# One hybrid layer step: gated unit, state-space mixer, convolutional feed-forward

A Trainium2 kernel in Tile, and a series of changes to it. Each change is traced through the code, then its result is given.

The kernel takes 256 prompt tokens and 64 sample tokens through a gated unit, a state-space mixer with short convolutions and a feed-forward block. `slab` loads weights through three-slot tags and splits them into a high and a low `F32R` part; `project` and `chunk_out` then sum three products per block in PSUM, with four slots in `mm` and four in `ms`. The root-mean-square normalisation factors come from `token_sums` or accumulated squares, go through `rsqrt_of` on the vector engine, and are turned into rows by `spread`. Background generators in `bg` are advanced by `tick` between weight parts, so gate, state and norm work is traced among the projections. Tile derives the semaphores from reads and writes; `issue_after` and `high_priority` only steer the order on the queues.

## The inputs

The reference program's inputs, by name, type and shape:

~~~text
x_prompt: float32 [1, 256, 2048]
x_sample: float32 [8, 8, 2048]
state_ssm: float32 [1, 8, 32, 64, 128]
state_ssm_conv: float32 [1, 8, 3, 3072]
state_ffn_conv: float32 [1, 8, 2, 11264]
norm_mix_pre: float32 [1, 2048]
w_in: float32 [1, 2048, 9248]
gate_ln_g: float32 [1, 2048]
gate_ln_b: float32 [1, 2048]
gate_w_s: float32 [1, 16, 128, 128]
gate_b_s: float32 [1, 16, 128]
ssm_conv_w: float32 [1, 4, 3072]
ssm_conv_b: float32 [1, 3072]
ssm_dt_bias: float32 [1, 32]
ssm_a_log: float32 [1, 32]
ssm_d: float32 [1, 32]
ssm_norm_w: float32 [1, 2048]
w_out: float32 [1, 4096, 2048]
norm_mix_post: float32 [1, 2048]
norm_ffn_pre: float32 [1, 2048]
ffn_w_up: float32 [1, 2048, 11264]
ffn_conv_w: float32 [1, 3, 11264]
ffn_conv_b: float32 [1, 11264]
ffn_w_down: float32 [1, 5632, 2048]
norm_ffn_post: float32 [1, 2048]
~~~

## The kernel

This version passes the check below. Parts that the changes do not touch are left out, as marked.

~~~python
from contextlib import ExitStack, nullcontext
from itertools import chain, islice, repeat
import concourse.bass as bass
import concourse.tile as tile
from concourse import mybir
from concourse._compat import with_exitstack
from concourse.masks import make_block_diagonal, make_identity, make_lower_triangular, make_upper_triangular
F32 = mybir.dt.float32
F32R = mybir.dt.float32r
I32 = mybir.dt.int32
AF = mybir.ActivationFunctionType
ALU = mybir.AluOpType
PSUM = bass.MemoryType.PSUM
DRAM = bass.MemoryType.DRAM
P = 128
NP = 256
NB, TS = 8, 8
NS = NB * TS
NT = NP + NS
D = 2048
KD = D // P
DFF = 5632
NF = DFF // P
NH = 32
EPS = 1e-6
EARLY = 10
D_COL = 4 * KD + 120 + 8 * NF
U0, V0, Z0, X0, B0, C0, DT0 = 0, 2048, 4096, 6144, 8192, 8704, 9216
@with_exitstack
def hybrid_step(
    ctx: ExitStack,
    tc: tile.TileContext,
    xT, state_ssm, sconv, fconv,
    x_tok, cols, w_in, gate_ln_g, gate_ln_b, gate_wT, gate_w8, gate_b_s,
    ssm_dt_bias, ssm_a_log, w_out, ffn_w_up, ffn_w_down,
    o_y, o_ssm_p, o_sconv_p, o_fconv_p, o_v_p,
    o_ssm_s, o_sconv_s, o_fconv_s, o_v_s,
):
    nc = tc.nc
    act, dve, pool, pe, sp = nc.scalar, nc.vector, nc.gpsimd, nc.tensor, nc.sync
    w_in, w_out, ffn_w_up, ffn_w_down = w_in[0], w_out[0], ffn_w_up[0], ffn_w_down[0]
    cp = ctx.enter_context(tc.tile_pool(name="cp", bufs=1))
    dr = ctx.enter_context(tc.tile_pool(name="dr", bufs=1, space=DRAM))
    wp = ctx.enter_context(tc.tile_pool(name="wp", bufs=3))
    tp = ctx.enter_context(tc.tile_pool(name="tp", bufs=2))
    mm = ctx.enter_context(tc.tile_pool(name="mm", bufs=4, space=PSUM))
    ms = ctx.enter_context(tc.tile_pool(name="ms", bufs=4, space=PSUM))
    def misc(name):
        return ms.tile([P, 512], F32, tag="ms", name=name)
    ident = cp.tile([P, P], F32, name="ident")
    with tc.high_priority(offset=200000):
        make_identity(nc, ident)
    ones = cp.tile([P, P], F32, name="ones")
    with tc.high_priority(offset=300000):
        dve.memset(ones, 1.0)
        ps = misc("early")
        for _ in range(EARLY):
            pe.matmul(ps[:, :P], ones, ones, start=True, stop=True)
    upper = cp.tile([P, P], F32, name="upper")
    later = cp.tile([P, P], F32, name="later")
    bd2 = cp.tile([P, P], F32, name="bd2")
    bsel = cp.tile([P, 4], F32, name="bsel")
    upper_s = cp.tile([P, NS], F32, name="upper_s")
    cmask = cp.tile([P, NB, 32], F32, name="cmask")
    bd = bd2[:NS, :NS]
    def masks():
        make_upper_triangular(nc, upper, 1.0, diag=True)
        make_lower_triangular(nc, later, 1.0, diag=False)
        make_block_diagonal(nc, bd2, TS)
        for r in range(4):
            rs = slice(32 * r, 32 * r + 32)
            pool.tensor_copy(bsel[rs], bd2[rs, rs].rearrange("p (b t) -> p b t", b=4)[:, :, 0])
        for r in range(2):
            rs = slice(64 * r, 64 * r + 64)
            dve.tensor_tensor(out=upper_s[rs], in0=upper[rs, rs], in1=bd2[rs, rs], op=ALU.mult)
        pool.memset(cmask, 1.0)
        cm4 = cmask.rearrange("p (h b) i -> p h b i", h=2)
        pool.affine_select(out=cm4, in_=cm4, pattern=[[0, 2], [-8, 4], [1, 32]],
                           compare_op=ALU.is_ge, fill=0.0, base=0, channel_multiplier=0)
        pool.affine_select(out=cm4, in_=cm4, pattern=[[0, 2], [8, 4], [-1, 32]],
                           compare_op=ALU.is_ge, fill=0.0, base=7, channel_multiplier=0)
    prm = cp.tile([P, cols.shape[1]], F32, name="prm")
    def col(i):
        return prm[:, i:i + 1]
    def first():
        return tc.high_priority(offset=200000)
    slab_load = []
    def slab(src):
        n = src.shape[2]
        with tc.high_priority(offset=100000):
            m = n * src.shape[1]
            raw = wp.tile([P, 1024], F32, tag="wraw", name="wraw", bufs=3)
            slab_load.append(sp.dma_start(raw[:, :m].rearrange("p (a n) -> p a n", n=n), src).ins)
            hi = wp.tile([P, 1024], F32R, tag="whi", name="whi", bufs=3)
            act.copy(hi[:, :m], raw[:, :m])
            lo = wp.tile([P, 1024], F32R, tag="wlo", name="wlo", bufs=3)
            dve.tensor_tensor(out=lo[:, :m], in0=raw[:, :m], in1=hi[:, :m].bitcast(F32), op=ALU.subtract)
        def block(k, c):
            o = k * n + c * P
            return hi[:, o:o + P], lo[:, o:o + P]
        return block
    def accumulate(ps, w, xhi, xlo, first, last):
        whi, wlo = w
        pe.matmul(ps, whi, xhi, start=first, stop=False)
        pe.matmul(ps, whi, xlo, start=False, stop=False)
        return pe.matmul(ps, wlo, xhi, start=False, stop=last).ins
    def rows_of(w, k0, nk, c0, n):
        return w[k0 * P:(k0 + nk) * P, c0:c0 + n].rearrange("(k p) n -> p k n", p=P)
    hT = [None, None]
    bg = []
    def tick():
        while bg:
            try:
                next(bg[0])
                return
            except StopIteration:
                bg.pop(0)
    def finish(task):
        while task in bg:
            tick()
    def project(w, c0, evac, width=512, spare=False, late=None, quiet=0, ready=None, small=0, after=None, ahead=1, rate=1, more=None):
        nb = width // P
        ps = [misc(f"ps_{c0}_{j}") if spare else mm.tile([P, 512], F32, tag="mm", name=f"ps_{c0}_{j}") for j in range(nb)]
        if more:
            ps += [misc(f"ps_{c0}_{j}") for j in range(nb, nb + 2)]
        def part(src, k0, nk, js):
            wb = slab(src)
            for c, j in enumerate(js):
                for k in range(nk):
                    kt = k0 + k
                    accumulate(ps[j][:, :NT], wb(k, c), hT[0][:, kt, :], hT[1][:, kt, :], kt == 0, kt == KD - 1)
                if kt == KD - 1 and late is None:
                    evac(j, ps[j])
            if k0 < KD - quiet:
                for _ in range(rate):
                    tick()
        cuts, k0 = [], 0
        if nb == 4:
            while k0 < KD - 4:
                cuts.append((k0, 1 if k0 < small else 2))
                k0 += cuts[-1][1]
        cuts += [(k, 4) for k in range(k0, KD, 4)]
        there = None
        for cut in cuts[:ahead] if ready else []:
            there = ready(*cut)
        for i, (k0, nk) in enumerate(cuts):
            with tc.issue_after(there or after) if there or after and i > 1 else nullcontext():
                if ready and i + ahead < len(cuts):
                    there = ready(*cuts[i + ahead])
                if nk < 4:
                    part(rows_of(w, k0, nk, c0, 512), k0, nk, range(4))
                    if more and k0 % 4 == 2:
                        part(rows_of(w, k0 - 2, 4, more, 256), k0 - 2, 4, (4, 5))
                else:
                    for h in range(nb // 2):
                        part(rows_of(w, k0, 4, c0 + 256 * h, 256), k0, 4, (2 * h, 2 * h + 1))
                    if more:
                        part(rows_of(w, k0, 4, more, 256), k0, 4, (4, 5))
        if late is not None:
            late += [(evac, j, p) for j, p in enumerate(ps)]
    acc = None
    pd_last = []
    def chunk_out(w, ck, hi, lo, begins, done=None, rate=1):
        for nb in range(KD):
            if nb % 2 == 0:
                wb = slab(rows_of(w, 4 * ck, 4, P * nb, 256))
            ps = mm.tile([P, 512], F32, tag="mm", name=f"pd_{ck}_{nb}")
            for k in range(4):
                made = accumulate(ps[:, :NT], wb(k, nb % 2), hi[:, k, :], lo[:, k, :], k == 0, k == 3)
            with first():
                if begins:
                    act.copy(acc[:, nb, :], ps[:, :NT])
                else:
                    dve.tensor_tensor(out=acc[:, nb, :], in0=acc[:, nb, :], in1=ps[:, :NT], op=ALU.add)
            if done is not None:
                done(nb)
            if nb % 2 == 1:
                for _ in range(rate):
                    tick()
        pd_last.append(made)
    def rsqrt_of(ss, scale, n, rows=P):
        v = tp.tile([P, n], F32, tag=f"rs_v{n}", name="rs_v")[:rows]
        r = tp.tile([P, n], F32, tag=f"rs_r{n}", name="rs_r", bufs=3)[:rows]
        t = tp.tile([P, n], F32, tag=f"rs_t{n}", name="rs_t")[:rows]
        dve.tensor_scalar(out=v, in0=ss, scalar1=scale, scalar2=EPS, op0=ALU.mult, op1=ALU.add)
        dve.tensor_scalar(out=r.bitcast(I32), in0=v.bitcast(I32), scalar1=-0.5, scalar2=float(0x5F3759DF),
                          op0=ALU.mult, op1=ALU.add)
        for _ in range(3):
            dve.scalar_tensor_tensor(out=t, in0=v, scalar=-0.5, in1=r, op0=ALU.mult, op1=ALU.mult)
            dve.tensor_tensor(out=t, in0=t, in1=r, op=ALU.mult)
            ins = dve.scalar_tensor_tensor(out=r, in0=t, scalar=1.5, in1=r, op0=ALU.add, op1=ALU.mult).ins
        rsqrt_ins.append(ins)
        return r
    rsqrt_ins = []
    def token_sums(*sqs):
        ps = misc("tsum")
        for c, o in enumerate((0, P, NT - P)):
            for i, sq in enumerate(sqs):
                pe.matmul(ps[:, c:c + 1], sq[:, o:o + P], ones[:, 0:1], start=i == 0, stop=i == len(sqs) - 1)
        return ps[:, 0:3]
    def spread(r, out=None):
        ps = misc("spread")
        for c, o in ((2, NT - P), (0, 0), (1, P)):
            pe.transpose(ps[:, o:o + P], r[:, c:c + 1].to_broadcast([P, P]), ident)
        if out is not None:
            act.copy(out, ps[:, :NT])
        return ps[:, :NT]
    def add_square(total, x, begins, adder=pool, place=("sq", 2)):
        if begins:
            act.activation(total, x, AF.Square)
        else:
            sq = tp.tile([P, NT], F32, tag=place[0], name="sq", bufs=place[1])
            act.activation(sq, x, AF.Square)
            adder.tensor_tensor(out=total, in0=total, in1=sq, op=ALU.add)
    dacs_d = dr.tile([NH, NT + NS], F32, name="dacs_d")
    tot_d = dr.tile([NH, NB], F32, name="tot_d")
    hp = ctx.enter_context(tc.tile_pool(name="hp", bufs=1))
    hT[0] = hp.tile([P, KD, NT], F32R, tag="h_hi", name="h_hi")
    hT[1] = hp.tile([P, KD, NT], F32R, tag="h_lo", name="h_lo")
    r1 = hp.tile([P, NT], F32, name="r1")
    acc = hp.tile([P, KD, NT], F32, name="acc_mix")
    d_col = prm[:, D_COL:D_COL + 16]
    bias_bc = cp.tile([P, NH], F32, name="bias_bc")
    a_bc = cp.tile([P, NH], F32, name="a_bc")
    prm_at = dict(zip(("norm", "sc", "fw0", "fw1", "fw2", "fb"),
                      ((0, KD, 2 * KD, 3 * KD), (4 * KD, 4 * KD + 96), *((4 * KD + 120 + 2 * NF * i,) for i in range(4)))))
    sst = cp.tile([P, 24, NB, 3], F32, name="sst")
    behind_r1 = []
    def params():
        with tc.issue_after(slab_load[-1]):
            sp.dma_start(prm, cols)
            sp.dma_start(sst, sconv)
            sp.dma_start(bias_bc, ssm_dt_bias[0:1, :].broadcast_to([P, NH]))
            sp.dma_start(a_bc, ssm_a_log[0:1, :].broadcast_to([P, NH]))
        there = tp.tile([P, 1], F32, name="r1_there")
        behind_r1.append(pool.tensor_copy(there, r1[:, 0:1]).ins)
    def scaled(ps, func, out):
        ev = tp.tile([P, NT], F32, tag="pv", name="ev", bufs=4)
        with first():
            dve.tensor_tensor(out=ev, in0=ps[:, :NT], in1=r1, op=ALU.mult)
        act.activation(out, ev, func)
    def split(hi, lo, x, scale=None):
        if scale is None:
            act.copy(hi, x)
            dve.tensor_tensor(out=lo, in0=x, in1=hi.bitcast(F32), op=ALU.subtract)
        else:
            act.activation(hi, x, AF.Copy, scale=scale)
            dve.scalar_tensor_tensor(out=lo, in0=x, scalar=scale, in1=hi.bitcast(F32), op0=ALU.mult, op1=ALU.subtract)
    def out_parts(pool_, name):
        return (pool_.tile([P, 4, NT], F32R, tag=f"{name}hi", name=f"{name}hi"),
                pool_.tile([P, 4, NT], F32R, tag=f"{name}lo", name=f"{name}lo"))
    TOK = ((0, P), (P, P), (NP, NS))
    def by_token(ps, x, c):
        pe.transpose(ps, x[:, P * c:P * c + P], ident)
    def fourfold(out, x):
        for i in range(2):
            act.copy(out[:, :, i], x[:, :, 32 * i:32 * i + 32].unsqueeze(2).to_broadcast([P, 4, 4, 32]))
        return out.rearrange("p k i q t -> p k (i q t)")
    with ExitStack() as mctx:
        op = mctx.enter_context(tc.tile_pool(name="op", bufs=1))
        bT = op.tile([P, 4, NT], F32, name="bT")
        cT = op.tile([P, 4, NT], F32, name="cT")
        pts = op.tile([P, 24, 3], F32, name="pts")
        LP = 347
        def conv_proj(c0, k0, out):
            def evac(j, ps):
                k = k0 + j
                pad = op.tile([P, LP], F32, tag="pad", name="pad", bufs=4)
                tokp = pad[:, 259:347].rearrange("p (b r) -> p b r", r=11)
                with first():
                    pool.memset(pad[:, 0:3], 0.0)
                    pool.tensor_copy(tokp[:, :, 0:3], sst[:, k])
                with first():
                    dve.tensor_tensor(out=pad[:, 3:259], in0=ps[:, :NP], in1=r1[:, :NP], op=ALU.mult)
                    dve.tensor_tensor(out=tokp[:, :, 3:11], in0=ps[:, NP:NT].rearrange("p (b t) -> p b t", b=NB),
                                      in1=r1[:, NP:].rearrange("p (b t) -> p b t", b=NB), op=ALU.mult)
                t = op.tile([P, LP], F32, tag="cv", name="cv", bufs=2)
                n = 344
                act.activation(t[:, :n], pad[:, 0:n], AF.Identity, scale=col(prm_at["sc"][0] + k), bias=col(prm_at["sc"][1] + k))
                for r in range(1, 4):
                    dve.scalar_tensor_tensor(out=t[:, :n], in0=pad[:, r:r + n], scalar=col(prm_at["sc"][0] + 24 * r + k), in1=t[:, :n],
                                             op0=ALU.mult, op1=ALU.add)
                pool.tensor_copy(sst[:, k], tokp[:, :, 8:11])
                pool.tensor_copy(pts[:, k, :], pad[:, 256:259])
                o = out(j)
                act.activation(o[:, :NP], t[:, :NP], AF.Silu)
                act.activation(o[:, NP:NT].rearrange("p (b t) -> p b t", b=NB),
                               t[:, 259:347].rearrange("p (b r) -> p b r", r=11)[:, :, 0:TS], AF.Silu)
            project(w_in, c0, evac, quiet=6)
        def heads_in(g):
            xs = op.tile([P, 4, NT], F32, tag="xs", name="xs", bufs=2)
            conv_proj(X0 + 512 * g, 4 * g, lambda j: xs[:, j, :])
            return xs
        dt = op.tile([P, 5, NH], F32, name="dt")
        nda = op.tile([P, 3, NH], F32, name="nda")
        dec = op.tile([P, 5, NH], F32, name="dec")
        ed = op.tile([P, 4, 4], F32, name="ed")
        tote = op.tile([P, NH, NB], F32, name="tote")
        def steps():
            ps_dt = mm.tile([P, 512], F32, tag="mm", name="ps_dt")
            for s in range(2):
                wb = slab(rows_of(w_in, 8 * s, 8, DT0 - 96, P))
                for k in range(8):
                    kt = 8 * s + k
                    accumulate(ps_dt[:, :NT], wb(k, 0), hT[0][:, kt, :], hT[1][:, kt, :], kt == 0, kt == KD - 1)
            dtf = op.tile([P, NT + NS + 2 * P], F32, tag="dtf", name="dtf", bufs=1)
# ... lines 307 to 311 left out
            yield
            ps = misc("dt_ps")
            for c in range(5):
                pe.transpose(ps[:, NH * c:NH * c + NH], dtf[96:, P * c:P * c + P], ident[96:, 96:])
# ... lines 316 to 318 left out
            e = op.tile([P, 5, NH], F32, name="sp_e")
            q = dec
            z2 = tp.tile([P, NT], F32, tag="pv", name="sp_z2", bufs=4)[:, :5 * NH].rearrange("p (c h) -> p c h", c=5)
            act.activation(e, dt, AF.Abs)
            act.activation(e, e, AF.Exp, scale=-1.0)
            dve.tensor_scalar(out=q, in0=e, scalar1=2.0, scalar2=None, op0=ALU.add)
            dve.reciprocal(q, q)
            dve.tensor_tensor(out=e, in0=e, in1=q, op=ALU.mult)
            dve.tensor_tensor(out=z2, in0=e, in1=e, op=ALU.mult)
            dve.tensor_scalar(out=q, in0=z2, scalar1=2.0 / 17, scalar2=2.0 / 15, op0=ALU.mult, op1=ALU.add)
            for n in (13, 11, 9, 7, 5, 3, 1):
                dve.tensor_tensor(out=q, in0=q, in1=z2, op=ALU.mult)
                dve.tensor_scalar(out=q, in0=q, scalar1=2.0 / n, scalar2=None, op0=ALU.add)
            yield
            dve.tensor_tensor(out=q, in0=q, in1=e, op=ALU.mult)
# ... lines 334 to 359 left out
            dacsT = op.tile([P, NT + NS + 2 * P], F32, tag="dtf", name="dacsT", bufs=1)[:, :NT + NS]
# ... lines 361 to 363 left out
            totc = op.tile([NH, NB], F32, name="totc")
# ... lines 365 to 371 left out
            later_s = tp.tile([P, NT], F32, tag="pv", name="later_s", bufs=4)[:NS, :2 * P].rearrange("p (r q t) -> p r q t", r=2, q=4)
# ... lines 373 to 382 left out
        with tc.tile_pool(name="gp", bufs=1) as gp:
            vt = gp.tile([P, 3, D], F32, name="vt")
# ... lines 385 to 388 left out
            held = gp.tile([P, 1], F32, name="held")
            k = 0
            with tc.high_priority(offset=300000):
                for n in (1, 1, 2, 4, 4, 4):
                    cs = slice(KD + NT * k if k else 0, KD + NT * (k + n))
                    act.dma_start(flat[:, cs], xT[:, cs])
                    k += n
                    if k == 2:
                        act.activation(held, ones[:, 0:1], AF.Square)
            x_split = []
            def x_ready(k0, nk):
                with tc.high_priority(offset=100000):
                    for kt in range(k0, k0 + nk):
                        x = xf[:, kt, :]
                        x_split.append(act.activation(hT[0][:, kt, :], x, AF.Copy, scale=pre[:, kt:kt + 1]).ins)
                        dve.scalar_tensor_tensor(out=hT[1][:, kt, :], in0=x, scalar=pre[:, kt:kt + 1],
                                                 in1=hT[0][:, kt, :].bitcast(F32), op0=ALU.mult, op1=ALU.subtract)
            ssq = gp.tile([P, 3, 2], F32, name="ssq1")
            pool.memset(ssq, 1.0)
            xp = acc.rearrange("p k n -> p (k n)")[:, :2 * D].rearrange("p (c d) -> p c d", c=2)
            by_tok = [(xp[:, c, D // 2 * i:D // 2 * (i + 1)], slice(0, P), slice(P * c, P * c + P), c, i)
                      for c in range(2) for i in range(2)]
            by_tok += [(t.rearrange("p k n -> p (k n)")[64:, :D // 2], slice(64, P), slice(NP, NT), 2, i) for i, t in enumerate((bT, cT))]
            def load_by_token():
                with tc.issue_after(x_split[5]):
                    for t, _, rows, c, i in by_tok:
                        pool.dma_start(t, x_tok[rows, D // 2 * i:D // 2 * (i + 1)])
            def x_squares():
                for n, (t, at, _, c, i) in enumerate(by_tok):
                    with tc.high_priority(offset=50000), tc.issue_after(x_split[min(15, 11 + n)]):
                        act.activation(t, t, AF.Square, accum_out=ssq[at, c, i:i + 1])
                with first():
                    ss1 = gp.tile([P, 3], F32, name="ss1")
                    dve.tensor_reduce(out=ss1, in_=ssq, axis=mybir.AxisListType.X, op=ALU.add)
                    return rsqrt_of(ss1, 1.0 / D, 3)
            def turned(g, vf):
                for c, (o, n) in enumerate(TOK):
                    ps = misc("vt_ps")
                    for j in range(4):
                        pe.transpose(ps[:n, P * j:P * j + P], vf[:, j, o:o + n], ident)
                    act.copy(vt[:n, c, 512 * g:512 * g + 512], ps[:n])
            vfs = [gp.tile([P, 4, NT], F32, tag="vf", name="vf", bufs=2) for _ in range(2)]
            late = []
            project(w_in, V0, lambda j, ps: scaled(ps, AF.Gelu, vfs[0][:, j, :]), ready=x_ready, small=4, ahead=0, late=late)
            load_by_token()
            def with_r1():
                yield
                with first():
                    r = x_squares()
                yield
                spread(r, r1)
                params()
                for ev, j, ps in late:
                    ev(j, ps)
            task = with_r1()
            next(task)
            bg.append(task)
            project(w_in, V0 + 512, lambda j, ps: scaled(ps, AF.Gelu, vfs[1][:, j, :]), width=256, spare=True)
            turned(0, vfs[0])
            project(w_in, V0 + 768, lambda j, ps: scaled(ps, AF.Gelu, vfs[1][:, 2 + j, :]), width=256)
            turned(1, vfs[1])
            for g in range(2, 4):
                vf = gp.tile([P, 4, NT], F32, tag="vf", name="vf", bufs=2)
                project(w_in, V0 + 512 * g, lambda j, ps: scaled(ps, AF.Gelu, vf[:, j, :]))
                turned(g, vf)
            mv = gp.tile([P, 3, 2], F32, name="mv")
            pool.memset(mv, 1.0)
            for c, (o, n) in enumerate(TOK):
                st = gp.tile([P, 4, 6], F32, tag="bn", name="bn", bufs=2)
# ... lines 458 to 461 left out
            for q in range(4):
                cs = slice(512 * q, 512 * q + 512)
                lg = gp.tile([P, 512], F32, tag="lg", name="lg", bufs=2)
                lb = gp.tile([P, 512], F32, tag="lb", name="lb", bufs=1)
                with tc.issue_after(behind_r1[0]):
                    pool.dma_start(lg, gate_ln_g[0:1, cs].broadcast_to([P, 512]))
                    pool.dma_start(lb, gate_ln_b[0:1, cs].broadcast_to([P, 512]))
                for c, (o, n) in enumerate(TOK):
                    v = vt[:n, c, cs]
                    dve.tensor_scalar(out=v, in0=v, scalar1=mv[:n, c, 0:1], scalar2=lr[:n, c:c + 1],
# ... lines 472 to 476 left out
            def gate_up(g):
                uf = gp.tile([P, 4, NT], F32, tag="vf", name="uf", bufs=2)
                project(w_in, U0 + 512 * g, lambda j, ps: scaled(ps, AF.Gelu, uf[:, j, :]))
                return uf
            def gate_mix(g, uf, res):
                wT = gp.tile([P, 4, P], F32, tag="wT", name="wT", bufs=1)
                w8 = gp.tile([NS, 4, TS], F32, tag="w8", name="w8", bufs=1)
                bs = gp.tile([P, 4, P], F32, tag="bs", name="bs", bufs=1)
                with tc.issue_after(behind_r1[0]):
                    pool.dma_start(wT, gate_wT[:, 4 * g:4 * g + 4, :])
                    pool.dma_start(w8, gate_w8[:, 4 * g:4 * g + 4, :])
                    pool.dma_start(bs, gate_b_s[0:1, 4 * g:4 * g + 4, :].broadcast_to([P, 4, P]))
                yield
                wS = gp.tile([NS, 4, NB, TS], F32, tag="wS", name="wS", bufs=1)
# ... lines 491 to 498 left out
                for j in range(4):
# ... lines 500 to 504 left out
                    s = tp.tile([P, NT], F32, tag="ev", name="s", bufs=2)
# ... lines 506 to 532 left out
        with tc.tile_pool(name="sd", bufs=1) as sd:
            btok = sd.tile([P, 2, 512], F32, name="btok")
            bsp = sd.tile([P, 2, 512], F32R, name="bsp")
            shared = op.tile([P, NT + NS + 2 * P], F32, tag="dtf", name="cb_cms", bufs=1)
# ... lines 537 to 539 left out
            x4 = fourfold(sd.tile([P, 4, 2, 4, 32], F32, tag="x4", name="b4", bufs=1), bT[:, :, NP:NT])
# ... lines 541 to 551 left out
            def by_head(ap):
                return ap.rearrange("p (h d) -> p h d", d=64)
            x_of = {0: x0}
            rest = []
            def ssd(g):
# ... lines 557 to 559 left out
                def load_state(b0):
                    st = sd.tile([P, 2, 512], F32, tag="st", name="st", bufs=2)
                    for b in range(2):
                        sp.dma_start(st[:, b], state_ssm[b0 + b, g])
                    return st
                def load_sums(j):
                    cs = sd.tile([P, 2, NT], F32, tag="cs", name="cs", bufs=3)
                    o = NS * (j // 2)
                    sp.dma_start(cs, dacs_d[h0 + 2 * j:h0 + 2 * j + 2, o:o + NT].unsqueeze(0).broadcast_to([P, 2, NT]))
                    return cs
                st = load_state(0)
                xdt = sd.tile([P, 3, 512], F32, tag="xdt", name="xdt", bufs=1)
                def times(out, ps, c, at=slice(0, P), h=slice(0, 8)):
                    n = h.stop - h.start
                    dve.tensor_tensor(out=by_head(out), in0=by_head(ps),
                                      in1=dt[at, c, h0 + h.start:h0 + h.stop].unsqueeze(2).to_broadcast([at.stop - at.start, n, 64]), op=ALU.mult)
                x4 = fourfold(sd.tile([P, 4, 2, 4, 32], F32, tag="x4", name="x4", bufs=1), xs[:, :, NP:NT])
# ... lines 577 to 585 left out
                xq = sd.tile([P, 2, 512], F32, tag="x4", name="xq", bufs=1)
# ... lines 587 to 604 left out
                def decayed(i, c):
                    xde = sd.tile([P, 512], F32, tag="xde", name="xde", bufs=1)
                    pool.tensor_tensor(out=by_head(xde), in0=by_head(xdt[:, c, :]),
                                      in1=dec[:, i, h0:h0 + 8].unsqueeze(2).to_broadcast([P, 8, 64]), op=ALU.mult)
                    return xde
                x0d = decayed(0, 0)
                xsp = sd.tile([P, 2, 512], F32R, tag="xsp", name="xsp", bufs=1)
# ... lines 612 to 620 left out
                s1 = sd.tile([P, 512], F32, tag="s1", name="s1", bufs=1)
                act.copy(s1, ps)
                ps_yo = misc("yo_ps")
                def with_c(b, st):
                    for r in range(2):
                        row = 64 * r + 32 * (b // 4)
                        pe.matmul(ps_yo[row:row + 32, :256], cms[:, b, :], st[:, 256 * r:256 * r + 256],
                                  start=b % 4 == 0, stop=b % 4 == 3, tile_position=(0, row))
                def picked(half):
                    bm = sd.tile([P, 4, P], F32R, tag="bm", name="bm", bufs=1)
                    pool.tensor_tensor(out=bm, in0=bsp[:, half, bs].bitcast(F32).unsqueeze(1).to_broadcast([P, 4, P]),
                                       in1=bsel.unsqueeze(2).to_broadcast([P, 4, P]), op=ALU.mult)
                    return bm
                def renewed(b0, st, bm):
                    for b in range(2):
                        pool.tensor_tensor(out=by_head(st[:, b]), in0=by_head(st[:, b]),
                                           in1=tote[:, h0:h0 + 8, b0 + b:b0 + b + 1].to_broadcast([P, 8, 64]), op=ALU.mult)
                    for b in range(2):
                        ps = misc("up_ps")
                        made = pe.matmul(ps, bm[:, (b0 + b) % 4], xsp[:, b0 // 4], start=True, stop=True)
                        dve.tensor_tensor(out=st[:, b], in0=st[:, b], in1=ps, op=ALU.add)
                    return made.ins
                def store_state(b0, st):
                    for b in range(2):
                        act.dma_start(o_ssm_s[b0 + b, g], st[:, b])
# ... lines 646 to 679 left out
                def places(hl):
                    return ((NS, P), (NS + P, P), (0, NS)) if hl < 4 else ((0, P), (P, P), (NP, NS))
                def decays(hl):
                    j, i = hl // 2, hl % 2
                    at = places(hl)
                    if i == 0:
                        cs = load_sums(j)
                        cpx = sd.tile([P, 2, P], F32, tag="cpx", name="cpx", bufs=2)
# ... lines 688 to 703 left out
                    def both(cols, w, x, **flags):
                        for i, m, _, cpx in pair:
                            hl = 2 * j + i
                            pe.matmul(ps[64 * i:64 * i + 64, cols], w(hl), x(hl, m, cpx), tile_position=(0, 64 * i), **flags)
                    def hs(hl):
                        return slice(64 * hl, 64 * hl + 64)
# ... lines 710 to 727 left out
                def final():
                    ps = misc("fin_ps")
                    made = pe.matmul(ps, btok[:, 1, bs], x1d, start=True, stop=True)
                    dve.tensor_tensor(out=s1, in0=s1, in1=ps, op=ALU.add)
                    act.dma_start(o_ssm_p[g], s1)
                    return made.ins
# ... lines 734 to 742 left out
            def heads_out(g, rate, later):
                ssq = hp.tile([P, NT], F32, tag="ssq", name="ssq")
                y = x_of.pop(g)
                def z_evac(j, ps):
                    if j == 0:
                        finish(tasks[g])
                    zs = tp.tile([P, NT], F32, tag="ev", name="zs", bufs=2)
                    with first():
                        scaled(ps, AF.Silu, zs)
                        dve.tensor_tensor(out=y[:, j, :], in0=y[:, j, :], in1=zs, op=ALU.mult)
                        add_square(ssq, y[:, j, :], j == 0, dve)
                project(w_in, Z0 + 512 * g, z_evac, quiet=4, rate=rate)
                def norm():
                    yield from repeat(None, later)
                    with first():
                        r = rsqrt_of(token_sums(ssq), 1.0 / 512, 3)
                    yield from repeat(None, later)
                    rb = spread(r)
                    res[g] += [h[:, KD - 4:] for h in hT] if g == 3 else out_parts(hp, "o")
                    for j in range(4):
                        dve.tensor_tensor(out=y[:, j, :], in0=y[:, j, :], in1=rb, op=ALU.mult)
                        split(res[g][0][:, j, :], res[g][1][:, j, :], y[:, j, :], col(prm_at["norm"][3] + 4 * g + j))
# ... lines 765 to 767 left out
            def heads_in_next(g):
                x_of[g] = heads_in(g)
                bg.append(tasks[g])
            bg.append(tasks[0])
            heads_in_next(1)
            chunk_out(w_out, 3, hi, lo, False, rate=2)
            norm = heads_out(0, 2, 2)
            heads_in_next(2)
            finish(norm)
            chunk_out(w_out, 4, *res[0], False, rate=2)
            norm = heads_out(1, 2, 2)
            heads_in_next(3)
            finish(norm)
            chunk_out(w_out, 5, *res[1], False, rate=2)
            norm = heads_out(2, 2, 3)
            norm3 = heads_out(3, 3, 2)
            finish(norm)
            chunk_out(w_out, 6, *res[2], False, rate=2)
            finish(norm3)
            sq2 = hp.tile([P, NT], F32, tag="ssq", name="sq2")
            def squares(nb):
                if nb < KD - 2:
                    add_square(sq2, acc[:, nb, :], nb == 0)
                else:
                    with first():
                        add_square(sq2, acc[:, nb, :], nb == 0, dve)
            bg.append(chain(repeat(None, 4), islice(rest[0], 2)))
            chunk_out(w_out, 7, *res[3], False, squares)
            act.dma_start(o_sconv_p, pts)
            act.dma_start(o_sconv_s, sst)
            with first():
                with tc.issue_after(pd_last[-1]):
                    made = rest[1]()
                with tc.issue_after(made):
                    ps = token_sums(sq2)
                r = rsqrt_of(ps, 1.0 / D, 3)
                behind = rsqrt_ins[-1]
                with tc.issue_after(behind):
                    made = next(rest[0])
                with tc.issue_after(made):
                    r2b = spread(r)
            sq3 = hp.tile([P, NT], F32, tag="ssq", name="sq3")
            xr, added = {}, []
            def load_x(q):
                xr[q] = op.tile([P, 4, NT], F32, tag="xs", name="xr", bufs=2)
                sp.dma_start(xr[q], xT[:, KD + 4 * q * NT:KD + (4 * q + 4) * NT].rearrange("p (k n) -> p k n", n=NT))
            def x1_ready(k0, nk):
                for kt in range(k0, k0 + nk):
                    q, k = kt // 4, kt % 4
                    a = acc[:, kt, :]
                    with first() if kt < 2 else tc.high_priority(offset=100000):
                        dve.scalar_tensor_tensor(out=a, in0=a, scalar=col(prm_at["norm"][0] + kt), in1=r2b, op0=ALU.mult, op1=ALU.mult)
                        added.append((dve if kt < 2 else pool).tensor_tensor(out=a, in0=a, in1=xr[q][:, k, :], op=ALU.add).ins)
                        split(hT[0][:, kt, :], hT[1][:, kt, :], a, col(prm_at["norm"][1] + kt))
                        if k == 3 and q < 2:
                            load_x(q + 2)
            load_x(0)
            load_x(1)
            up0 = []
            project(ffn_w_up, 0, None, late=up0, ready=x1_ready, after=behind, ahead=1, more=DFF)
            sq3b = tp.tile([P, NT], F32, tag="pv", name="sq3b", bufs=4)
            with tc.issue_after(added[11]):
                for kt in range(KD):
                    add_square((sq3, sq3b)[kt % 2], acc[:, kt, :], kt < 2, (pool, dve)[kt % 2], ("pv", 4))
            with tc.issue_after(behind):
                for _ in rest[0]:
                    pass
    x1 = acc
    with tc.tile_pool(name="fp", bufs=1) as fp:
        r3 = fp.tile([P, NT], F32, name="r3")
        LF = 338
        ptf = fp.tile([P, 2 * NF, 2], F32, name="ptf")
        def ffn_up(g):
            fst = fp.tile([P, 2, 4, NB, 2], F32, tag="fst", name="fst", bufs=2)
# ... lines 842 to 844 left out
            stg = fp.tile([P, 2, 4, NB, 2], F32, tag="stg", name="stg", bufs=2)
            gcv = fp.tile([P, 4, LF], F32, tag="gcv", name="gcv", bufs=2)
            hi = fp.tile([P, 4, NT], F32R, tag="fhi", name="fhi", bufs=2)
            lo = fp.tile([P, 4, NT], F32R, tag="flo", name="flo", bufs=2)
            def evac(half, j, ps):
                k = NF * half + 4 * g + j
                n = 336
                pad = fp.tile([P, LF], F32, tag="pad", name="pad", bufs=5)
                tokp = pad[:, 258:338].rearrange("p (b r) -> p b r", r=10)
                pool.memset(pad[:, 0:2], 0.0)
                pool.tensor_copy(tokp[:, :, 0:2], fst[:, half, j])
                with first():
                    dve.tensor_tensor(out=pad[:, 2:258], in0=ps[:, :NP], in1=r3[:, :NP], op=ALU.mult)
                    dve.tensor_tensor(out=tokp[:, :, 2:10], in0=ps[:, NP:NT].rearrange("p (b t) -> p b t", b=NB),
                                      in1=r3[:, NP:].rearrange("p (b t) -> p b t", b=NB), op=ALU.mult)
                if half == 0:
                    t = gcv[:, j, :]
                else:
                    t = fp.tile([P, LF], F32, tag="ucv", name="ucv", bufs=2)
                act.activation(t[:, :n], pad[:, 0:n], AF.Identity, scale=col(prm_at["fw0"][0] + k), bias=col(prm_at["fb"][0] + k))
                for r in range(1, 3):
                    dve.scalar_tensor_tensor(out=t[:, :n], in0=pad[:, r:r + n], scalar=col(prm_at[f"fw{r}"][0] + k), in1=t[:, :n],
                                             op0=ALU.mult, op1=ALU.add)
                pool.tensor_copy(stg[:, half, j], tokp[:, :, 8:10])
                pool.tensor_copy(ptf[:, k, :], pad[:, 256:258])
                if half == 0:
                    act.activation(t[:, :n], t[:, :n], AF.Gelu_apprx_tanh)
                    return
                gt = gcv[:, j, :]
                a = fp.tile([P, NT], F32, tag="a", name="a", bufs=2)
                dve.tensor_tensor(out=a[:, :NP], in0=t[:, :NP], in1=gt[:, :NP], op=ALU.mult)
                dve.tensor_tensor(out=a[:, NP:].rearrange("p (b t) -> p b t", b=NB),
                                  in0=t[:, 258:338].rearrange("p (b r) -> p b r", r=10)[:, :, 0:TS],
                                  in1=gt[:, 258:338].rearrange("p (b r) -> p b r", r=10)[:, :, 0:TS], op=ALU.mult)
                split(hi[:, j, :], lo[:, j, :], a)
            if g == 0:
                ps = misc("ps_one")
                for i in range(2):
                    wb = slab(rows_of(ffn_w_up, 8 * i, 8, DFF + 256, P))
                    for k in range(8):
                        kt = 8 * i + k
                        accumulate(ps[:, :NT], wb(k, 0), hT[0][:, kt, :], hT[1][:, kt, :], kt == 0, kt == KD - 1)
                    if i == 0:
                        with first():
                            r = rsqrt_of(token_sums(sq3, sq3b), 1.0 / D, 3)
                with first():
                    spread(r, r3)
                up0.append((None, 6, ps))
                for _, j, ps in up0:
                    evac(j // 4, j % 4, ps)
                ps = mm.tile([P, 512], F32, tag="mm", name="ps_other")
                for i in range(2):
                    wb = slab(rows_of(ffn_w_up, 8 * i, 8, DFF + 384, P))
                    for k in range(8):
                        kt = 8 * i + k
                        accumulate(ps[:, :NT], wb(k, 0), hT[0][:, kt, :], hT[1][:, kt, :], kt == 0, kt == KD - 1)
                evac(1, 3, ps)
            else:
                for half in range(2):
                    project(ffn_w_up, DFF * half + 512 * g, lambda j, ps: evac(half, j, ps))
            for half in range(2):
                k = NF * half + 4 * g
                act.dma_start(o_fconv_s[:, k:k + 4], stg[:, half])
            return hi, lo
        sq4 = fp.tile([P, NT], F32, name="sq4")
        def last(nb):
            a = acc[:, nb, :]
            add_square(sq4, a, nb == 0, pool if nb < KD - 2 else dve)
            act.activation(a, a, AF.Copy, scale=col(prm_at["norm"][2] + nb))
        NG = NF // 4
        nxt = ffn_up(0)
        for g in range(NG):
# ... lines 917 to 919 left out
            if g == 0:
                acc = fp.tile([P, KD, NT], F32, name="acc_ffn")
            chunk_out(ffn_w_down, g, hi, lo, g == 0, last if g == NG - 1 else None)
        act.dma_start(o_fconv_p, ptf)
        r4 = spread(rsqrt_of(token_sums(sq4), 1.0 / D, 3))
        n = 2
        for q in range(KD // n):
# ... lines 927 to 931 left out
_OUTS = [
# ... lines 933 to 940 left out
    def blocks(v):
        return v.reshape(-1, P).T
    def states(v, n):
        return v.reshape(v.shape[0], v.shape[1], n, P).transpose(3, 2, 0, 1)
# ... lines 945 to 964 left out
def returned(r):
    import numpy as np
    y = r["out_y"].transpose(2, 1, 0).reshape(NT, D)
    def rows(v):
        return np.moveaxis(v, (1, 0), (-2, -1)).reshape(*v.shape[2:], -1)
    def heads(v):
        return v.transpose(0, 1, 3, 2).reshape(1, -1, NH, 64, P)
    out = (y[:NP][None], y[NP:].reshape(NB, TS, D), heads(r["out_ssm_state_prompt"][None]),
           rows(r["out_ssm_conv_prompt"])[None, None], rows(r["out_ffn_conv_prompt"])[None, None],
           r["out_chunk_v_prompt"], heads(r["out_ssm_state_sample"]),
           rows(r["out_ssm_conv_sample"])[None], rows(r["out_ffn_conv_sample"])[None], r["out_chunk_v_sample"])
    return tuple(np.ascontiguousarray(v) for v in out)
def kernel(**inputs):
# ... lines 978 to 984 left out
    args = [nc.dram_tensor(name, a.shape, _mybir.dt.from_np(a.dtype), kind="ExternalInput").ap() for name, a in arrays.items()]
    for name, shape in _OUTS:
        args.append(nc.dram_tensor(f"out_{name}", shape, _mybir.dt.float32, kind="ExternalOutput").ap())
# ... lines 988 to 992 left out
~~~

## The check

Each version is built for the chip and then run in the instruction-level simulator with its race detector on. The run must end, and the outputs must be finite and agree with the reference within bounds. A version can fail by a data race (a PSUM bank conflict among them), a semaphore race, a deadlock, NaN or inf, wrong values, a read of memory that it has not written, or a refusal by the build. The simulator fills memory that was never written with NaN and refuses most reads of bytes that still belong to an earlier tile. Tile gives a tile its slot at its first write; tiles of one tag take their slots in the order in which the code first writes them, while other ready work may be reordered; a deadlock over slots is found when the kernel is built.

## Change 1, to the kernel above

~~~diff
--- before.py
+++ after.py
@@ -415,7 +415,7 @@
                         pool.dma_start(t, x_tok[rows, D // 2 * i:D // 2 * (i + 1)])
             def x_squares():
                 for n, (t, at, _, c, i) in enumerate(by_tok):
-                    with tc.high_priority(offset=50000), tc.issue_after(x_split[min(15, 11 + n)]):
+                    with tc.high_priority(offset=50000), tc.issue_after(x_split[10 + n]):
                         act.activation(t, t, AF.Square, accum_out=ssq[at, c, i:i + 1])
                 with first():
                     ss1 = gp.tile([P, 3], F32, name="ss1")
@@ -887,8 +887,7 @@
                     if i == 0:
                         with first():
                             r = rsqrt_of(token_sums(sq3, sq3b), 1.0 / D, 3)
-                with first():
-                    spread(r, r3)
+                spread(r, r3)
                 up0.append((None, 6, ps))
                 for _, j, ps in up0:
                     evac(j // 4, j % 4, ps)
~~~

The change makes the squares in `x_squares` follow `x_split[10 + n]` instead of `x_split[min(15, 11 + n)]`, and takes `spread(r, r3)` in `ffn_up(0)` out of `first()`. Two things are to be checked: whether `spread` still gets an `ms` slot and fills `r3` before the `up0` evacuations that free PSUM need it, and whether `x_split` holds all sixteen entries when `x_squares` indexes it.

In `ffn_up(0)` the two extra `up0` tiles and `ps_one` hold three of the four `ms` slots until `evac` multiplies them by `r3`. `token_sums` takes the fourth for `tsum`, whose only reader is the first `dve.tensor_scalar` of `rsqrt_of`; that needs no `r3`, so the slot comes back and `spread` takes it. `first()` sets a priority and no dependency. The transposes still read `r`, `act.copy(out, ps[:, :NT])` still writes `r3`, and the evacuations traced after it read `r3`, so Tile orders them by that write. The second half of `ps_one` needs only slabs and `hT`, and cannot hold `spread` back for good.

`by_tok` has 4 + 2 = 6 entries, so `10 + n` runs from 10 to 15. The `V0` projection cuts `KD` = 16 into four cuts of 1, four of 2 and one of 4; with `ahead=0` each passes through `x_ready`, which appends sixteen splits. `x_squares` is called from the first tick of the next projection, when all sixteen exist.

Verdict: it passes the check.

Result: the version passed the check.

## Change 2, to the kernel above

~~~diff
--- before.py
+++ after.py
@@ -44,9 +44,13 @@
     wp = ctx.enter_context(tc.tile_pool(name="wp", bufs=3))
     tp = ctx.enter_context(tc.tile_pool(name="tp", bufs=2))
     mm = ctx.enter_context(tc.tile_pool(name="mm", bufs=4, space=PSUM))
-    ms = ctx.enter_context(tc.tile_pool(name="ms", bufs=4, space=PSUM))
+    ms = ctx.enter_context(tc.tile_pool(name="ms", bufs=1, space=PSUM))
+    turn = [0, 1, 2, 3]
+    def bank(i, name):
+        return ms.tile([P, 512], F32, tag=f"ms{i}", name=name)
     def misc(name):
-        return ms.tile([P, 512], F32, tag="ms", name=name)
+        turn.append(turn.pop(0))
+        return bank(turn[-1], name)
     ident = cp.tile([P, P], F32, name="ident")
     with tc.high_priority(offset=200000):
         make_identity(nc, ident)
~~~

The change replaces the four-slot `ms` tag by four one-slot tags, `ms0` to `ms3`, which `misc` hands out in a fixed rotation. Two things are to be checked: whether no tile needed to produce `r3` is given a bank that the two extra `up0` tiles hold until `r3` exists, and whether the `spare` tiles of `project` keep their banks clear of the `spread` that writes `r1`.

In `ffn_up(0)`, `ps_one`, `tsum` and `spread` are three consecutive requests over four banks, while the `up0` extras hold two until `evac` reads `r3`. At least one request meets a held bank, so the rotation does not secure this place. The two `spare` tiles and the `spread` for `r1` are also consecutive, since `x_squares` calls no `misc`; they get three different banks, and that place holds.

An earlier circle stands in `ssd`. `yo_ps` gathers all eight `b` through `with_c`, so its one-slot bank is kept until b = 7. `st` has two slots of two `b` each, and the one-slot `bm` keeps pair 4 from its `renewed` until the matmul for b = 3 has run, so `load_state(6)` needs the `renewed` of pair 2 to get as far as that matmul. Each `renewed` calls `misc("up_ps")` twice; the fourth request after `yo_ps`, for b = 3, returns to its bank.

That `up_ps` waits for `yo_ps`; `yo_ps` waits for `with_c` at b = 6; this waits for `load_state(6)`; the load waits for the slot of pair 2 or of pair 4; either waits for the matmul into this `up_ps`. None of these can move.

Verdict: it deadlocks.

Result: the version deadlocked.

~~~text
DeadlockException: Deadlock detected!
Tile bm_4991 (needed by I-4992, InstTensorTensor from kernel.py::635) is waiting for a slot of tag 'bm' (without tag= or offset=, a tile's tag is its name) of pool 'sd' (bufs=1); all of that tag's slots are held by bm_4715.
Tile cs_5258 (needed by I-5259, InstDMACopy from kernel.py::572) is waiting for a slot of tag 'cs' (without tag= or offset=, a tile's tag is its name) of pool 'sd' (bufs=3); all of that tag's slots are held by cs_5091, cs_5140, cs_5199.
Tile cpx_5201 (needed by I-5202, InstActivation from kernel.py::692) is waiting for a slot of tag 'cpx' (without tag= or offset=, a tile's tag is its name) of pool 'sd' (bufs=2); all of that tag's slots are held by cpx_5093, cpx_5142.
[cut]
~~~

## Change 3, on top of change 1

~~~diff
--- before.py
+++ after.py
@@ -157,7 +157,7 @@
                     if more:
                         part(rows_of(w, k0, 4, more, 256), k0, 4, (4, 5))
         if late is not None:
-            late += [(evac, j, p) for j, p in enumerate(ps)]
+            late += [(evac, j, ps[j]) for j in range(nb)]
     acc = None
     pd_last = []
     def chunk_out(w, ck, hi, lo, begins, done=None, rate=1):
~~~

The change makes `project` append only its first `nb` PSUM tiles to `late`, where before it appended every tile in `ps`. Two things are to be checked: whether all eight blocks of `ffn_up(0)` still reach `evac` when `up0` is filled by a call with `more=DFF`, and whether every part of `hi`, `lo`, `stg` and `ptf` is written before it is read.

The call that fills `up0` has the default `width=512`, so `nb` is 4, while `more=DFF` makes `ps` six tiles long. `range(nb)` appends blocks 0 to 3 only. `ffn_up(0)` adds block 6 by `up0.append((None, 6, ps))` and block 7 by `evac(1, 3, ps)`. Six of eight blocks reach `evac`; blocks 4 and 5, which are half 1 with j = 0 and 1, are summed in PSUM and read by nobody.

`evac` is the only writer of `stg[:, half, j]`, through `pool.tensor_copy(stg[:, half, j], tokp[:, :, 8:10])`. Thus `stg[:, 1, 0]` and `stg[:, 1, 1]` have no writer. The closing `act.dma_start(o_fconv_s[:, k:k + 4], stg[:, half])` reads all four j of half 1, so it reads two blocks of bytes that this tile never wrote.

`hi[:, 0:2]`, `lo[:, 0:2]` and two columns of `ptf` have the same gap. Their readers, `chunk_out` and the final store, are traced after `ffn_up(0)` has issued its own store, so `stg` is likely met first.

Verdict: it reads memory that it has not written, or goes out of bounds.

Result: the version read memory that it had not written, or went out of bounds.

~~~text
RuntimeError: Attempt to read data for sbuf tensor stg_9580 (id: 1064) accessed memory that's potentially conflicting with
  - bT_112 (line 261, id: 22)
~~~

## Change 4, on top of change 1

~~~diff
--- before.py
+++ after.py
@@ -44,9 +44,13 @@
     wp = ctx.enter_context(tc.tile_pool(name="wp", bufs=3))
     tp = ctx.enter_context(tc.tile_pool(name="tp", bufs=2))
     mm = ctx.enter_context(tc.tile_pool(name="mm", bufs=4, space=PSUM))
-    ms = ctx.enter_context(tc.tile_pool(name="ms", bufs=4, space=PSUM))
+    ms = ctx.enter_context(tc.tile_pool(name="ms", bufs=1, space=PSUM))
+    turn = [0, 1, 2, 3]
+    def bank(i, name):
+        return ms.tile([P, 512], F32, tag=f"ms{i}", name=name)
     def misc(name):
-        return ms.tile([P, 512], F32, tag="ms", name=name)
+        turn.append(turn.pop(0))
+        return bank(turn[-1], name)
     ident = cp.tile([P, P], F32, name="ident")
     with tc.high_priority(offset=200000):
         make_identity(nc, ident)
@@ -118,11 +122,11 @@
     def finish(task):
         while task in bg:
             tick()
-    def project(w, c0, evac, width=512, spare=False, late=None, quiet=0, ready=None, small=0, after=None, ahead=1, rate=1, more=None):
+    def project(w, c0, evac, width=512, banks=None, late=None, quiet=0, ready=None, small=0, after=None, ahead=1, rate=1, more=None):
         nb = width // P
-        ps = [misc(f"ps_{c0}_{j}") if spare else mm.tile([P, 512], F32, tag="mm", name=f"ps_{c0}_{j}") for j in range(nb)]
-        if more:
-            ps += [misc(f"ps_{c0}_{j}") for j in range(nb, nb + 2)]
+        names = [f"ps_{c0}_{j}" for j in range(nb + (2 if more else 0))]
+        ps = [mm.tile([P, 512], F32, tag="mm", name=x) for x in names[:0 if banks and not more else nb]]
+        ps += [bank(i, x) for i, x in zip(banks or (), names[len(ps):])]
         def part(src, k0, nk, js):
             wb = slab(src)
             for c, j in enumerate(js):
@@ -157,7 +161,7 @@
                     if more:
                         part(rows_of(w, k0, 4, more, 256), k0, 4, (4, 5))
         if late is not None:
-            late += [(evac, j, p) for j, p in enumerate(ps)]
+            late += [(evac, j, ps[j]) for j in range(nb)]
     acc = None
     pd_last = []
     def chunk_out(w, ck, hi, lo, begins, done=None, rate=1):
@@ -443,7 +447,10 @@
             task = with_r1()
             next(task)
             bg.append(task)
-            project(w_in, V0 + 512, lambda j, ps: scaled(ps, AF.Gelu, vfs[1][:, j, :]), width=256, spare=True)
+            turn.remove(0)
+            turn.remove(1)
+            project(w_in, V0 + 512, lambda j, ps: scaled(ps, AF.Gelu, vfs[1][:, j, :]), width=256, banks=(0, 1))
+            turn.extend((0, 1))
             turned(0, vfs[0])
             project(w_in, V0 + 768, lambda j, ps: scaled(ps, AF.Gelu, vfs[1][:, 2 + j, :]), width=256)
             turned(1, vfs[1])
@@ -796,6 +803,7 @@
             act.dma_start(o_sconv_p, pts)
             act.dma_start(o_sconv_s, sst)
             with first():
+                turn[:] = 3, 2, 0, 1
                 with tc.issue_after(pd_last[-1]):
                     made = rest[1]()
                 with tc.issue_after(made):
@@ -804,8 +812,10 @@
                 behind = rsqrt_ins[-1]
                 with tc.issue_after(behind):
                     made = next(rest[0])
+                turn[:] = 2, 3
                 with tc.issue_after(made):
                     r2b = spread(r)
+                turn[:] = 3,
             sq3 = hp.tile([P, NT], F32, tag="ssq", name="sq3")
             xr, added = {}, []
             def load_x(q):
@@ -824,7 +834,7 @@
             load_x(0)
             load_x(1)
             up0 = []
-            project(ffn_w_up, 0, None, late=up0, ready=x1_ready, after=behind, ahead=1, more=DFF)
+            project(ffn_w_up, 0, None, late=up0, ready=x1_ready, after=behind, ahead=1, more=DFF, banks=(0, 1))
             sq3b = tp.tile([P, NT], F32, tag="pv", name="sq3b", bufs=4)
             with tc.issue_after(added[11]):
                 for kt in range(KD):
~~~

The change splits `ms` into four one-slot tags, steers them through `turn` and `banks`, and appends only the first `nb` tiles to `late`. Two things are to be checked: whether `ps_one`, `tsum` and `spread` in `ffn_up(0)` can take turns in the banks left in `turn` without waiting on one another, and whether `up0` still brings blocks 4 and 5 to `evac`.

`turn[:] = 3,` leaves one entry, so `ps_one`, `tsum` and `spread` all ask for `ms3`. `ps_one` keeps it until `evac` reads `r3`, and `r3` comes from `tsum`: a circle over one slot. `range(nb)` with `nb` = 4 leaves blocks 4 and 5 out of `up0`, so `stg[:, 1, 0:2]` would be read unwritten. Both faults stand after `ssd`, and the second shows only when a built kernel runs.

During `ssd`, `turn.extend((0, 1))` has restored four entries, so the fourth request after any tile returns to its bank. `yo_ps` keeps its bank until `with_c` has taken all eight `b`. `st` has two slots of two `b`, and the one-slot `bm` keeps pair 4 from its `renewed` until the matmul for b = 3 has run, so `load_state(6)` needs the `renewed` of pair 2 to get as far as that matmul. The two `renewed` calls of pairs 0 and 2 make four `up_ps` requests.

The fourth, for b = 3, waits for `yo_ps`; `yo_ps` waits for `with_c` at b = 6; this waits for `load_state(6)`; the load waits for the slot of pair 2 or of pair 4; either waits for the matmul into this `up_ps`. The build cannot place them.

Verdict: it deadlocks.

Result: the version deadlocked.

~~~text
DeadlockException: Deadlock detected!
Tile bm_4991 (needed by I-4992, InstTensorTensor from kernel.py::638) is waiting for a slot of tag 'bm' (without tag= or offset=, a tile's tag is its name) of pool 'sd' (bufs=1); all of that tag's slots are held by bm_4715.
Tile cs_5258 (needed by I-5259, InstDMACopy from kernel.py::575) is waiting for a slot of tag 'cs' (without tag= or offset=, a tile's tag is its name) of pool 'sd' (bufs=3); all of that tag's slots are held by cs_5091, cs_5140, cs_5199.
Tile cpx_5201 (needed by I-5202, InstActivation from kernel.py::695) is waiting for a slot of tag 'cpx' (without tag= or offset=, a tile's tag is its name) of pool 'sd' (bufs=2); all of that tag's slots are held by cpx_5093, cpx_5142.
[cut]
~~~

## Change 5, on top of change 1

~~~diff
--- before.py
+++ after.py
@@ -415,7 +415,7 @@
                         pool.dma_start(t, x_tok[rows, D // 2 * i:D // 2 * (i + 1)])
             def x_squares():
                 for n, (t, at, _, c, i) in enumerate(by_tok):
-                    with tc.high_priority(offset=50000), tc.issue_after(x_split[10 + n]):
+                    with tc.high_priority(offset=50000), tc.issue_after(x_split[min(15, 11 + n)]):
                         act.activation(t, t, AF.Square, accum_out=ssq[at, c, i:i + 1])
                 with first():
                     ss1 = gp.tile([P, 3], F32, name="ss1")
~~~

The change makes each square in `x_squares` follow `x_split[min(15, 11 + n)]` instead of `x_split[10 + n]`, so the last two share one predecessor. Two things are to be checked: whether `x_split` holds every entry indexed when `x_squares` runs and none of these splits depends on a square, and whether each square still waits for its `load_by_token` transfer and fills its part of `ssq` before the reduce.

The indices become 11, 12, 13, 14, 15 and 15 for the six entries of `by_tok`. `x_ready` appends one split per `kt`, and the `V0` projection with `ahead=0` calls it for every cut: 4 × 1 + 4 × 2 + 4 = 16 entries, the last at index 15. `x_squares` starts at a tick inside the projection of `V0 + 512`, after all sixteen were traced. A split writes `hT[0]`, and the squares, which write `t` and `ssq`, are traced later, so no split takes its data from a square and the edge to it cannot turn back.

`load_by_token` writes each `t` by `pool.dma_start`, and `act.activation(t, t, AF.Square, ...)` reads the same bytes, so Tile puts a semaphore wait between them. `issue_after` adds a queue order and removes no wait; two squares behind one split are legal. The six `accum_out` cells are distinct pairs `(c, i)`, written over `pool.memset(ssq, 1.0)`, and the rows below 64 of c = 2 keep 1.0. `dve.tensor_reduce` reads `ssq` afterwards and waits for all of these writers.

Verdict: it passes the check.

Result: the version passed the check.
